# A change to a kernel

A Trainium2 kernel in raw Bass. Each change is traced through the code before it is run; then its result is given, and at the end why.

## The inputs

From the reference program:

~~~python
D_MODEL = 1024
BATCH = 1
SEQ = 512
DEPTH = 2
CONV_CH = D_MODEL // 2
CONV_WIDTH = 31
SGU_CH = D_MODEL // 2
SGU_GROUPS = 8
SGU_GROUP_CH = SGU_CH // SGU_GROUPS
SGU_CHUNK = 128
EVEN_IN = 2 * CONV_CH + 2 * SGU_CH
ATTN_GROUPS = ((128, 1), (512, 4), (2048, 16))
N_ATTN_GROUPS = len(ATTN_GROUPS)
HEADS_PER_GROUP = 8
HEAD_DIM = 128
ATTN_WIDTH = HEADS_PER_GROUP * HEAD_DIM
ODD_IN = N_ATTN_GROUPS * 3 * ATTN_WIDTH
ATTN_BLOCK = 128
ROT_DIM = HEAD_DIM // 4
ROPE_THETA = 500000.0
FFN_HIDDEN = ((-(-8 * D_MODEL // 3) + 255) // 256) * 256
N_EVEN = (DEPTH + 1) // 2
N_ODD = DEPTH // 2
DN_ALPHA = (2.0 * DEPTH) ** 0.25
DN_BETA = (8.0 * DEPTH) ** -0.25
LN_EPS = 1e-5
kernel_name = 'hybrid_conv_sgu_dilated_attn_deepnorm'
_drawn_inputs = setup_inputs
def setup_inputs(seed: int = 0) -> dict:
    key = jax.random.key(seed)
    ks = jax.random.split(key, 20)
    f32 = jnp.float32
    def nrm(k, shape, scale):
        return jax.random.normal(k, shape, f32) * scale
    x = jax.random.normal(ks[0], (BATCH, SEQ, D_MODEL), f32)
    positions = jnp.broadcast_to(jnp.arange(SEQ, dtype=jnp.int32), (BATCH, SEQ))
    ev_w_in = nrm(ks[1], (N_EVEN, D_MODEL, EVEN_IN), D_MODEL ** -0.5)
    ev_conv_w = nrm(ks[2], (N_EVEN, CONV_WIDTH, CONV_CH), CONV_WIDTH ** -0.5)
    ev_conv_b = nrm(ks[3], (N_EVEN, CONV_CH), 0.02)
    ev_conv_ln_g = 1.0 + nrm(ks[4], (N_EVEN, CONV_CH), 0.05)
    ev_conv_ln_b = nrm(ks[5], (N_EVEN, CONV_CH), 0.02)
    ev_sgu_ln_g = 1.0 + nrm(ks[6], (N_EVEN, SGU_CH), 0.05)
    ev_sgu_ln_b = nrm(ks[7], (N_EVEN, SGU_CH), 0.02)
    ev_w_spatial = nrm(ks[8], (N_EVEN, SGU_GROUPS, SGU_CHUNK, SGU_CHUNK), SGU_CHUNK ** -0.5)
    ev_b_spatial = 1.0 + nrm(ks[9], (N_EVEN, SGU_GROUPS, SGU_CHUNK), 0.1)
    ev_w_out = nrm(ks[10], (N_EVEN, CONV_CH + SGU_CH, D_MODEL), DN_BETA * (CONV_CH + SGU_CH) ** -0.5)
    od_w_qkv = nrm(ks[11], (N_ODD, D_MODEL, ODD_IN), D_MODEL ** -0.5)
    od_w_out = nrm(ks[12], (N_ODD, ATTN_WIDTH, D_MODEL), DN_BETA * ATTN_WIDTH ** -0.5)
    ffn_w_gate = nrm(ks[13], (DEPTH, D_MODEL, FFN_HIDDEN), D_MODEL ** -0.5)
    ffn_w_up = nrm(ks[14], (DEPTH, D_MODEL, FFN_HIDDEN), D_MODEL ** -0.5)
    ffn_w_down = nrm(ks[15], (DEPTH, FFN_HIDDEN, D_MODEL), DN_BETA * FFN_HIDDEN ** -0.5)
    ln_g = 1.0 + nrm(ks[16], (DEPTH, 2, D_MODEL), 0.05)
    ln_b = nrm(ks[17], (DEPTH, 2, D_MODEL), 0.02)
    return {'x': x, 'positions': positions,
            'ev_w_in': ev_w_in, 'ev_conv_w': ev_conv_w, 'ev_conv_b': ev_conv_b,
            'ev_conv_ln_g': ev_conv_ln_g, 'ev_conv_ln_b': ev_conv_ln_b,
            'ev_sgu_ln_g': ev_sgu_ln_g, 'ev_sgu_ln_b': ev_sgu_ln_b,
            'ev_w_spatial': ev_w_spatial, 'ev_b_spatial': ev_b_spatial, 'ev_w_out': ev_w_out,
            'od_w_qkv': od_w_qkv, 'od_w_out': od_w_out,
            'ffn_w_gate': ffn_w_gate, 'ffn_w_up': ffn_w_up, 'ffn_w_down': ffn_w_down,
            'ln_g': ln_g, 'ln_b': ln_b}
def setup_inputs(seed=0):
    import zlib
    import numpy as np
    out = dict(_drawn_inputs(seed))
    spreads = {}
    factors = {'ev_conv_b': 8.0,
     'ev_conv_ln_g': 6.241,
     'ev_conv_ln_b': 25.919,
     'ev_sgu_ln_g': 8.0,
     'ev_sgu_ln_b': 43.976,
     'ev_b_spatial': 3.469}
    for name, (base, spread) in spreads.items():
        noise = np.random.default_rng([zlib.crc32(name.encode()), seed]).standard_normal(out[name].shape)
        drawn = base * np.exp(spread * noise) if base else spread * noise
        out[name] = __import__('jax').numpy.asarray(drawn.astype(out[name].dtype))
    for name, factor in factors.items():
        out[name] = (out[name] * factor).astype(out[name].dtype)
    return out
~~~

## The kernel

This version passes the check below. Parts that the changes do not touch are left out, as marked.

~~~python
from contextlib import ExitStack
import numpy as np
import concourse.bass as bass
from concourse import mybir
F32 = mybir.dt.float32
F32R = mybir.dt.float32r
I32 = mybir.dt.int32
ACT = mybir.ActivationFunctionType
ALU = mybir.AluOpType
AXX = mybir.AxisListType.X
P = 128
D_MODEL = 1024
SEQ = 512
TILES = SEQ // P
# ... lines 15 to 23 left out
ROT = DH // 4
ROPE_THETA = 500000.0
NG = 3
DIL = 4
FFN = 2816
KF = FFN // P
# ... lines 30 to 32 left out
MASKED = -3.0e38
SHIFT_TILES = TILES - 1
SCALED_PARTS = 5
SLAB = 1024
RING = 4
N_IN, N_OUT, N_UP, N_DOWN, N_ATT = 16, 8, 2 * KF, KF, 72
# ... lines 39 to 41 left out
S_DOWN0 = S_UP0 + N_UP
S_ATT = S_DOWN0 + N_DOWN
# ... lines 44 to 50 stand in the diff
V_SLABS = NG * 4
TURN_SLABS = QK_SLABS + V_SLABS
BLOCKS_A = 2 * TILES - 1
BLOCKS = BLOCKS_A + 2 * TILES
PLAIN_TILES = 2
UNITS = KF - PLAIN_TILES
HALF = SEQ // 2
WARM_PRODUCTS = 10
KH = KD // 2
HT_FIRST = 3
HT_RING = 9
# ... lines 62 to 64 left out
MT = P // DIL
# ... lines 66 to 78 left out
    own = np.where(row >= col, 0.0, MASKED)
# ... lines 80 to 86 left out
    half = ROT // 2
# ... lines 88 to 91 left out
def trunk(nc, x, positions, ev_w_in, ev_conv_w, ev_conv_b, ev_conv_ln_g, ev_conv_ln_b, ev_sgu_ln_g,
# ... lines 93 to 95 left out
    with ctx:
        def sb(name, shape, dt=F32, scope=ctx):
            return scope.enter_context(nc.sbuf_tensor(name, shape, dt))
        def sem(name):
            return ctx.enter_context(nc.semaphore(name))
# ... lines 101 to 104 left out
        w_stage = [stage[:, j, :] for j in range(RING)]
        w_hi = [sb(f"w_hi{j}", [P, SLAB], F32R) for j in range(RING)]
        w_lo = [sb(f"w_lo{j}", [P, SLAB], F32R) for j in range(RING)]
# ... lines 108 to 123 left out
        pq = ctx.enter_context(nc.psum_tensor("pq", [P, 8, 512], F32))
# ... lines 125 to 140 left out
        with ExitStack() as s:
            ht = sb("ht", [P, KF, SEQ], F32, s)
            hr_hi = sb("hr_hi", [P, HT_FIRST, SEQ], F32R, s)
            hr_lo = sb("hr_lo", [P, HT_FIRST, SEQ], F32R, s)
            xs_hi = sb("xs_hi", [P, 3, KH, HALF], F32R, s)
            xs_lo = sb("xs_lo", [P, 3, KH, HALF], F32R, s)
            sums = sb("sums", [P, 3, SEQ], F32, s)
            gate = sb("gate", [P, 2, SEQ], F32, s)
# ... lines 149 to 152 left out
            def ht_rows(k):
                slot = k % HT_RING
                if slot < HT_FIRST:
                    return hr_hi[:, slot, :], hr_lo[:, slot, :]
# ... lines 157 to 162 stand in the diff
            pos_i = ones[:, :].bitcast(I32)
        with ExitStack() as s:
# ... lines 165 to 180 left out
            m_den = sb("m_den", [P, QUAD, TILES], F32, s)
# ... lines 182 to 187 stand in the diff
        w_loaded = [sem(f"w_loaded{j}") for j in range(RING)]
        w_hi_ready = sem("w_hi_ready")
        w_lo_ready = sem("w_lo_ready")
        w_used = sem("w_used")
# ... lines 192 to 234 left out
        acc_done = sem("acc_done")
# ... lines 236 to 261 left out
        s12_lo_set = sem("s12_lo_set")
        s3_lo_set = sem("s3_lo_set")
        d_lo_set = sem("d_lo_set")
        a1_used = sem("a1_used")
        s12_used = sem("s12_used")
        s3_used = sem("s3_used")
        p3_done = sem("p3_done")
        d_used = sem("d_used")
# ... lines 270 to 277 left out
        gate_set = sem("gate_set")
# ... lines 279 to 284 stand in the diff
        near_done = sem("near_done")
# ... lines 286 to 321 left out
        def plain(slab):
            return slab - sum(min(max(slab - up - RING, 0), N_UP - RING) for up in (S_UP0, S_UP1))
# ... lines 324 to 369 left out
        def head_rows(head):
            t_hi, t_lo = (ot_hi, ot_lo) if head < QUAD else (xt_hi, xt_lo)
# ... lines 372 to 374 left out
        class Link:
            def __init__(self, eng, which):
                self.eng, self.sem, self.n = eng, which, 0
            def mark(self, ins):
                ins.then_inc(self.sem, 1)
                self.n = self.n + 1
# ... lines 381 to 386 stand in the diff
            def cols(w, c):
# ... lines 388 to 390 left out
            def rows(w, k):
                return chunks(w)[:, k:k + 1, :]
# ... lines 393 to 404 left out
            if S_ATT <= slab < S_OUT1:
                turn, n = divmod(slab - S_ATT, TURN_SLABS)
                if n < QK_SLABS:
                    return cols(od_w_qkv[0], (n // 2 % NG * 3 + n % 2) * HEADS + turn * QUAD + n // (2 * NG))
                g, a = divmod(n - QK_SLABS, 4)
                return square(od_w_qkv[0], 2 * a, (g * 3 + 2) * HEADS * DH + turn * QUAD * DH)
            if S_DOWN0 <= slab < S_ATT:
# ... lines 412 to 419 stand in the diff
            def load_view(slab, turns, view):
                slot = slab % RING
                behind_units = [(up // S_UP1, slab - up - N_UP) for up in (S_UP0, S_UP1)
                                if up + N_UP <= slab < up + N_UP + RING]
                if behind_units:
                    layer, j = behind_units[0]
# ... lines 426 to 432 stand in the diff
            def load_ln(e, layer, which):
                if e:
                    sp.wait_ge(x_normed, 2 * SHIFT_TILES * e)
                    sp.wait_ge(x_normed_end, 2 * e)
                if e == 2:
                    sp.wait_ge(qk_set, HEADS * NG)
# ... lines 439 to 441 left out
            sp.dma_start(ident[:, :], ident_in).then_inc(ident_loaded, 16)
            for i in range(TILES):
                sp.dma_start(x_res[:, i, :], x[0, i * P:(i + 1) * P, :]).then_inc(x_loaded[i], 16)
# ... lines 445 to 465 left out
            def load_up(first, layer):
# ... lines 467 to 471 left out
                with sp.Fori(2, N_UP // RING) as t:
                    for j in range(RING):
                        slot = (first + j) % RING
# ... lines 475 to 498 stand in the diff
            for half in range(2):
                cols = slice(half * 512, (half + 1) * 512)
                sp.wait_ge(x_normed_end, 2 * 3 + half + 1)
                sp.dma_start(out[0, SHIFT_TILES * P:SEQ, cols], x_res[:, SHIFT_TILES, cols]).then_inc(out_stored, 16)
            sp.wait_ge(out_stored, 16 * (TILES + 1))
        @block.gpsimd
        def _(pool):
# ... lines 506 to 508 left out
            def split_low(slab, turns=0):
                pool.wait_ge(w_hi_ready, plain(slab) + 1 + RING * turns)
                pool.tensor_tensor(w_lo[slab % RING][:, :], w_stage[slab % RING][:, :],
                                   w_hi[slab % RING][:, :].bitcast(F32), ALU.subtract).then_inc(w_lo_ready, 1)
# ... lines 513 to 517 left out
            def norm(e, following):
                if e < 3:
                    split_low(following)
                add_shift(e, 0)
                add_shift(e, 1)
                if e < 3:
                    split_low(following + 1)
                add_shift(e, 2)
                if e < 3:
                    split_low(following + 2)
                    if e in (0, 2):
                        keep_x(e, following)
                    else:
                        split_low(following + 3)
# ... lines 532 to 559 left out
            def feed_forward(down, e):
                with pool.Fori(0, N_DOWN // RING) as t:
                    for j in range(RING):
                        split_low(down + j, t)
# ... lines 564 to 577 stand in the diff
                pe.wait_ge(w_lo_ready, plain(slab) + 1 + RING * turns)
            def columns(slab, bank, tiles=(0, TILES)):
                hi, lo = (w[slab % RING][:, :].rearrange("p (k n) -> p k n", n=P) for w in (w_hi, w_lo))
# ... lines 581 to 591 left out
            def columns_behind_norm(first, banks, e):
                pe.wait_ge(xt_set, 2 * TILES * (e + 1) + 4)
                for j, bank in enumerate(banks):
                    slab_ready(first + j)
                    columns(first + j, bank, (0, 2))
                    if j == 1:
                        turn_x(e + 1, 2)
                        turn_x(e + 1, 3)
# ... lines 600 to 611 stand in the diff
                    if e and i < SHIFT_TILES:
                        pe.wait_ge(x_normed, 2 * ((e - 1) * SHIFT_TILES + i) + half + 1)
                    elif e:
# ... lines 615 to 746 left out
            def finish_tiles(e, slab, rows):
                for j in range(3):
                    slab_ready(slab + j)
                for i in range(TILES):
                    for j, (t_hi, t_lo) in enumerate(rows):
                        last = both_halves(slab + j, t_hi, t_lo, i, False, j == 2)
                        if i == TILES - 1:
                            last.then_inc(w_used, 1)
                            if j < 2 and e < 3:
                                turn_x(e + 1, j)
                    if i < TILES - 1:
                        last.then_inc(acc_done, 1)
            for k in range(CC):
                pe.wait_ge(mixlo_set, CC + k + 1)
# ... lines 761 to 766 stand in the diff
                b11 = [t[:, 0:KH, lo_half] for t in (xt_hi, xt_lo)]
# ... lines 768 to 771 left out
                def block_product(bank, slot, half, x_block, first):
                    if slot is None:
                        hi, lo = (half_chunks(t[:, 0, 2 * half:2 * half + 2, :].rearrange("p k n -> p (k n)"))
                                  for t in (xs_hi, xs_lo))
                    else:
                        hi, lo = (half_chunks(w[(up + slot) % RING][:, half * 512:(half + 1) * 512]) for w in (w_hi, w_lo))
                    o = bank[:, lo_half]
                    for k in range(KH):
                        pe.matmul(o, hi[:, k, :], x_block[0][:, k, :], start=(first and k == 0), stop=False,
                                  skip_group_check=True)
# ... lines 782 to 830 left out
                columns(up + 3, 5).then_inc(w_used, 1)
# ... lines 832 to 843 left out
                difference(last, last % 2)
# ... lines 845 to 850 stand in the diff
                        pe.wait_ge(hid_set, done + KF - 1)
                        whole_rows(down, *ht_rows(0), first=True, banks_read=(hid_set, done + KF))
                    else:
                        whole_rows(down + k, *ht_rows(k))
                pe.wait_ge(ht_set, done + KF)
# ... lines 856 to 998 left out
        def _(act):
            def split_high(slab, turns=0):
                act.wait_ge(w_loaded[slab % RING], 16 * (slab // RING + 1) + 16 * turns)
                behind_units = [(up // S_UP1, slab - up - N_UP) for up in (S_UP0, S_UP1)
                                if up + N_UP <= slab < up + N_UP + RING]
                if behind_units:
                    layer, j = behind_units[0]
# ... lines 1006 to 1018 stand in the diff
                    if e == 1:
                        squares, values_in = ht[:, 2 * i:2 * i + 2, :], tile_banks(i)
# ... lines 1021 to 1043 left out
                def split(j):
                    if e < 3:
                        split_high(following + j)
# ... lines 1047 to 1060 stand in the diff
                root(2)
                split(1)
# ... lines 1063 to 1157 left out
            def feed_forward(layer, up, down, e):
# ... lines 1159 to 1204 left out
                def keep_q2(u, par):
                    act.wait_ge(q2_done, base + u + 1)
                    act.wait_ge(hid_set, done + u + 1)
                    act.activation(gate[:, par, 0:HALF], unit_banks(par)[1][:, 0:HALF], ACT.Copy).then_inc(q2_kept_set, 1)
                def keep_z(u, par, static=None):
# ... lines 1210 to 1212 left out
                    act.activation(z_kept[:, :], unit_banks(par)[2][:, 0:HALF], ACT.Copy).then_inc(z_kept_set, 1)
                def unit_gate(u, par):
                    act.wait_ge(c12_set, base + u + 1)
                    act.activation(gate[:, par, :], gate[:, par, :], ACT.Silu).then_inc(gate_set, 1)
                def high_ht(k):
                    act.wait_ge(hid_set, done + k + 1)
                    if k >= HT_RING:
                        act.wait_ge(w_used, plain(down + k - HT_RING) + 1)
# ... lines 1221 to 1226 stand in the diff
                    keep_q2(u + 1, 1 - par)
                    if static is None or static < UNITS - 2:
# ... lines 1229 to 1231 left out
                    if static == UNITS - 2:
# ... lines 1233 to 1239 stand in the diff
                high_a1(0, 0, 0)
                high_x(2, xs_hi[:, 1, :, :], x_v, -1.0)
# ... lines 1242 to 1246 left out
                act.wait_ge(w_used, plain(up) + RING)
# ... lines 1248 to 1253 left out
                with act.Fori(0, (UNITS - 4) // 2) as t:
                    for j in range(2):
                        unit_step(2 * t + 1 + j, 1 - j)
# ... lines 1257 to 1262 stand in the diff
                high_ht(2)
                unit_gate(last, last % 2)
                split_high(down + 3)
# ... lines 1266 to 1396 left out
        def _(dve):
            link = Link(dve, dve_link)
            def x_low(e, i):
                for half in range(2):
                    n = 2 * TILES * e + 2 * i + half + 1
                    dve.wait_ge(xt_hi_set, n)
# ... lines 1403 to 1410 stand in the diff
                summed = halves(x_res[:, i, :]) if final_tile(e, i) else banks
                link.mark(dve.scalar_tensor_tensor(out=summed, in0=halves(x_res[:, i, :]), scalar=ALPHA, in1=banks,
                                                   op0=ALU.mult, op1=ALU.subtract if e % 2 else ALU.add,
# ... lines 1414 to 1417 left out
            def norm_gain(e, i):
# ... lines 1419 to 1429 left out
                dve.scalar_tensor_tensor(out=banks, in0=banks, scalar=neg_mean[:, i:i + 1], in1=halves(norm_g[:, :]),
                                         op0=ALU.add, op1=ALU.mult).then_inc(x_gained, 1)
# ... lines 1432 to 1434 left out
            def norm_end(e, i):
# ... lines 1436 to 1439 left out
                for half in range(2):
# ... lines 1441 to 1456 stand in the diff
                norm_gain(e, 2)
                norm_scale(e, 2)
                norm_in(e, 3)
                norm_gain(e, 3)
                norm_end(e, 3)
                low(2)
                low(3)
# ... lines 1464 to 1621 left out
            def feed_forward(layer, up, e):
# ... lines 1623 to 1700 left out
                def corner_22(u, par):
# ... lines 1702 to 1704 left out
                    dve.tensor_tensor(bank_u[:, HALF:SEQ], bank_u[:, 0:HALF], z_kept[:, :], ALU.add).then_inc(c22_set, 1)
                def corner_12(u, par):
                    dve.wait_ge(p3_done, base + u + 1)
                    dve.tensor_tensor(gate[:, par, HALF:SEQ], u_kept[:, par, :], unit_banks(par)[2][:, 0:HALF], ALU.add
                                      ).then_inc(c12_set, 1)
                def unit_hidden(u, par):
                    dve.wait_ge(gate_set, done + PLAIN_TILES + u + 1)
                    dve.wait_ge(c22_set, base + u + 1)
                    dve.wait_ge(d_used, base + u + 1)
                    dve.tensor_tensor(ht[:, bass.ds(u + PLAIN_TILES, 1), :].rearrange("p a n -> p (a n)"),
                                      unit_banks(par)[0], gate[:, par, :], ALU.mult).then_inc(hid_set, 1)
                def low_ht(k):
# ... lines 1717 to 1722 stand in the diff
                    low_s12(u + 1)
# ... lines 1724 to 1729 left out
                    if more:
                        sum31(u + 2, par, None if static is None else static + 2)
# ... lines 1732 to 1738 stand in the diff
                    unit_hidden(u, par)
# ... lines 1740 to 1757 left out
                with dve.Fori(0, (UNITS - 4) // 2) as t:
                    for j in range(2):
                        unit_step(2 * t + 1 + j, 1 - j)
# ... lines 1761 to 1766 stand in the diff
                for k in range(2, KF):
                    low_ht(k)
                    if layer == 0 and k in (8, 9, 10, 11):
# ... lines 1770 to 1925 left out
~~~

## The check

Each version is built for the chip and then run in the instruction-level simulator with its race detector on. The run must end, and the outputs must be finite and agree with the reference within bounds. A version can fail by a data race, a semaphore race, a deadlock, NaN or inf, wrong values, a read of memory that it has not written, or a refusal by the build. The simulator fills memory that was never written with NaN and refuses most reads of bytes that still belong to an earlier tile.

## Change 1, to the kernel above

~~~diff
--- before.py
+++ after.py
@@ -44,7 +44,14 @@
 S_OUT1 = S_ATT + N_ATT
 S_UP1 = S_OUT1 + N_OUT
 S_DOWN1 = S_UP1 + N_UP
-N_SLABS = S_DOWN1 + N_DOWN
+PAIRS = KF // 2
+FRONT_ROWS = 2
+SUM4_SLABS = (PAIRS + 1) // 2
+S_REST = S_DOWN1 + 2 * PAIRS
+S_SUM4 = S_REST + FRONT_ROWS
+S_ROWS = S_SUM4 + SUM4_SLABS
+N_SLABS = S_ROWS + PAIRS - FRONT_ROWS
+OP_SLOTS = 4
 QUAD = 4
 TURNS = HEADS // QUAD
 QK_SLABS = QUAD * NG * 2
@@ -157,6 +164,19 @@
                 n, half = divmod(slot - HT_FIRST, 2)
                 chunks = slice(2 * half, 2 * half + 2)
                 return tuple(t[:, n, chunks, :].rearrange("p k n -> p (k n)") for t in (xs_hi, xs_lo))
+            def pair_blocks(j):
+                return ht[:, 2 * j:2 * j + 2, :].rearrange("p a (b n) -> p (a b) n", n=HALF)
+            def pair_sums(j):
+                return sums[:, :, :].rearrange("p a n -> p (a n)").rearrange("p (s b n) -> p s b n", s=2, n=HALF)[:, j % 2, :, :]
+            def op_slot(slot):
+                if slot == 0:
+                    return tuple(t[:, 0:2, :].rearrange("p a n -> p (a n)") for t in (hr_hi, hr_lo))
+                return tuple(t[:, (1, 0, 2)[slot - 1], :, :].rearrange("p k n -> p (k n)") for t in (xs_hi, xs_lo))
+            def op_pair(j):
+                return op_slot(j % OP_SLOTS)
+            def op_row(m):
+                half = slice((m % 2) * 512, (m % 2) * 512 + 512)
+                return tuple(t[:, half] for t in op_slot((PAIRS - OP_SLOTS + m // 2) % OP_SLOTS))
             x_r1, x_v, x_t4, x_t3 = (ht_room(10 + 2 * n, 2) for n in range(4))
             x_kept = ht_room(18, 4)
             rot_tmp = gate[:, 0, :].rearrange("p (n t) -> p n t", n=4)
@@ -182,6 +202,7 @@
             m_fac = sb("m_fac", [P, QUAD, TILES], F32, s)
             fac_tok = sb("fac_tok", [P, TILES, QUAD], F32, s)
             fac_far = sb("fac_far", [P, DIL, QUAD], F32, s)
+            t_rows = nc.dram_tensor("t_rows", (2 * PAIRS + SUM4_SLABS, P, SLAB), F32, kind="Internal").ap()
             v_rows = nc.dram_tensor("v_rows", (TURNS, SEQ, QUAD * DH), F32, kind="Internal").ap()
             far_rows = nc.dram_tensor("far_rows", (TURNS, SEQ * 2 * QUAD), F32, kind="Internal").ap()
             fac_rows = nc.dram_tensor("fac_rows", (TURNS, SEQ * QUAD), F32, kind="Internal").ap()
@@ -279,6 +300,16 @@
         hid_set = sem("hid_set")
         hthi_set = sem("hthi_set")
         ht_set = sem("ht_set")
+        t_copied = sem("t_copied")
+        t_two = sem("t_two")
+        t_three = sem("t_three")
+        t_four = sem("t_four")
+        h_sum_set = sem("h_sum_set")
+        op_hi_set = sem("op_hi_set")
+        op_lo_set = sem("op_lo_set")
+        m_done = sem("m_done")
+        m5_kept_set = sem("m5_kept_set")
+        corner_set = sem("corner_set")
         qk_copied = sem("qk_copied")
         qk_set = sem("qk_set")
         rot_read = sem("rot_read")
@@ -381,6 +412,15 @@
                 return self.n
             def wait(self, value=None):
                 self.eng.wait_ge(self.sem, self.n if value is None else value)
+        def row_blocks(slab):
+            if S_SUM4 <= slab < S_ROWS:
+                q = slab - S_SUM4
+                return ht[:, 4 * q + 1:min(4 * q + 4, KF):2, 0:HALF]
+            return pair_blocks(row_pair(slab))[:, 0:4:3, :]
+        def slab_width(slab):
+            return SLAB // 2 if slab == S_ROWS - 1 else SLAB
+        def row_pair(slab):
+            return slab - S_REST if slab < S_SUM4 else slab - S_ROWS + FRONT_ROWS
         def slab_view(slab):
             def chunks(w):
                 return w.rearrange("(k p) n -> p k n", p=P)
@@ -412,8 +452,12 @@
                 return rows(ffn_w_down[0], slab - S_DOWN0)
             if S_OUT1 <= slab < S_UP1:
                 return rows(od_w_out[0], slab - S_OUT1)
-            if slab >= S_DOWN1:
-                return rows(ffn_w_down[1], slab - S_DOWN1)
+            if S_DOWN1 <= slab < S_REST:
+                return t_rows[slab - S_DOWN1].unsqueeze(1)
+            if S_SUM4 <= slab < S_ROWS:
+                return t_rows[2 * PAIRS + slab - S_SUM4][:, 0:slab_width(slab)].unsqueeze(1)
+            if slab >= S_REST:
+                return rows(ffn_w_down[1], 2 * row_pair(slab) + 1)
             raise ValueError("this slab is addressed in its loop")
         @block.sync
         def _(sp):
@@ -426,7 +470,7 @@
                     sp.wait_ge(d_lo_set if j % 2 else s4_set, layer * UNITS + UNITS - 1 + j // 2)
                 elif slab >= RING:
                     sp.wait_ge(w_lo_ready, plain(slab - RING) + 1 + RING * turns)
-                dst = w_stage[slot][:, :].rearrange("p (k n) -> p k n", k=view.shape[1])
+                dst = w_stage[slot][:, 0:slab_width(slab)].rearrange("p (k n) -> p k n", k=view.shape[1])
                 sp.dma_start(dst, view).then_inc(w_loaded[slot], 16)
             def load(slab):
                 load_view(slab, 0, slab_view(slab))
@@ -475,24 +519,26 @@
                         sp.wait_ge(d_lo_set if j % 2 else s4_set, base + 2 * t - 3 + j // 2)
                         sp.dma_start(w_stage[slot].rearrange("p (k n) -> p k n", n=P),
                                      gate_up[j % 2][:, :, 2 * t + j // 2, :]).then_inc(w_loaded[slot], 16)
-            def load_down(first, layer, e):
+            def load_down(first, layer, e, end):
+                if layer:
+                    sp.wait_ge(t_four, 16 * PAIRS)
                 load(first)
                 load(first + 1)
                 load_ln(e, layer, 1)
-                for slab in range(first + 2, first + N_DOWN):
+                for slab in range(first + 2, end):
                     load(slab)
             load_up(S_UP0, 0)
             for q in range(TILES):
                 sp.dma_start(pos_i[q * ROT:(q + 1) * ROT], positions[:, q * P:(q + 1) * P].partition_broadcast(ROT)
                              ).then_inc(rot_loaded, 16)
-            load_down(S_DOWN0, 0, 1)
+            load_down(S_DOWN0, 0, 1, S_ATT)
             for slab in range(S_ATT, S_OUT1):
                 load(slab)
             load_ln(2, 1, 0)
             for slab in range(S_OUT1, S_UP1):
                 load(slab)
             load_up(S_UP1, 1)
-            load_down(S_DOWN1, 1, 3)
+            load_down(S_DOWN1, 1, 3, N_SLABS)
             for i in range(SHIFT_TILES):
                 sp.wait_ge(x_normed, 2 * (3 * SHIFT_TILES + i + 1))
                 sp.dma_start(out[0, i * P:(i + 1) * P, :], x_res[:, i, :]).then_inc(out_stored, 16)
@@ -564,14 +610,41 @@
                 for slab in range(down + N_DOWN // RING * RING, down + N_DOWN):
                     split_low(slab)
                 norm(e, down + N_DOWN)
+            def block_sums(j, step):
+                left, right = slice(0, 512), slice(512, SLAB)
+                upper, lower = (ffn_w_down[1][(2 * j + n) * P:(2 * j + n + 1) * P, :] for n in range(2))
+                both, own = t_rows[2 * j], t_rows[2 * j + 1]
+                four = t_rows[2 * PAIRS + j // 2][:, (j % 2) * 512:(j % 2) * 512 + 512]
+                if step == 0:
+                    pool.dma_start(own, upper).then_inc(t_copied, 16)
+                elif step == 1:
+                    pool.dma_start(both.rearrange("p (a n) -> p a n", a=2),
+                                   lower[:, right].unsqueeze(1).broadcast_to([P, 2, 512])).then_inc(t_copied, 16)
+                    pool.dma_start(four, lower[:, left]).then_inc(t_copied, 16)
+                elif step == 2:
+                    pool.wait_ge(t_copied, 48 * (j + 1))
+                    pool.dma_start(both.rearrange("p (a n) -> p a n", a=2),
+                                   upper[:, right].unsqueeze(1).broadcast_to([P, 2, 512]), accum_op=ALU.add
+                                   ).then_inc(t_two, 16)
+                elif step == 3:
+                    pool.dma_start(own[:, right], upper[:, left], accum_op=ALU.add).then_inc(t_two, 16)
+                elif step == 4:
+                    pool.wait_ge(t_two, 32 * (j + 1))
+                    pool.dma_start(both[:, left], upper[:, left], accum_op=ALU.add).then_inc(t_three, 16)
+                else:
+                    pool.wait_ge(t_three, 16 * (j + 1))
+                    pool.dma_start(four, both[:, left], accum_op=ALU.add).then_inc(t_four, 16)
             feed_forward(S_DOWN0, 1)
-            with pool.Fori(0, N_ATT // RING - 1) as t:
-                for j in range(RING):
-                    split_low(S_ATT + RING + j, t)
+            for n, slab in enumerate(range(S_ATT + RING, S_OUT1)):
+                split_low(slab)
+                if n < 6 * PAIRS:
+                    block_sums(*divmod(n, 6))
             for slab in range(S_OUT1, S_UP1):
                 split_low(slab)
             norm(2, S_UP1)
-            feed_forward(S_DOWN1, 3)
+            for slab in range(S_DOWN1, S_DOWN1 + RING):
+                split_low(slab)
+            norm(3, N_SLABS)
         @block.tensor
         def _(pe):
             def slab_ready(slab, turns=0):
@@ -600,12 +673,12 @@
                 pe.wait_ge(xt_set, 2 * TILES * (e + 2))
                 for j, bank in enumerate(banks):
                     columns(first + j, bank, (2, TILES)).then_inc(w_used, 1)
-            def tokens(slab, base, width, bank, t_hi, t_lo, tile, first, end):
+            def tokens(slab, base, width, bank, t_hi, t_lo, tile, first, end, resumed=False):
                 hi, lo = (w[slab % RING][:, base:base + width] for w in (w_hi, w_lo))
                 o = bank[:, 0:width]
-                pe.matmul(o, t_hi[:, tile * P:(tile + 1) * P], hi, start=first, stop=False)
-                pe.matmul(o, t_hi[:, tile * P:(tile + 1) * P], lo, start=False, stop=False)
-                return pe.matmul(o, t_lo[:, tile * P:(tile + 1) * P], hi, start=False, stop=end)
+                pe.matmul(o, t_hi[:, tile * P:(tile + 1) * P], hi, start=first, stop=False, skip_group_check=resumed)
+                pe.matmul(o, t_hi[:, tile * P:(tile + 1) * P], lo, start=False, stop=False, skip_group_check=resumed)
+                return pe.matmul(o, t_lo[:, tile * P:(tile + 1) * P], hi, start=False, stop=end, skip_group_check=resumed)
             def turn_x(e, i):
                 for half in range(2):
                     bank = turn_bank(e, i, half)
@@ -761,6 +834,78 @@
                 if k == 0:
                     whole_rows(S_OUT0 + 4, mix_hi[:, 0, :], mix_lo[:, 0, :])
             finish_tiles(0, S_OUT0 + 5, [(mix_hi[:, row, :], mix_lo[:, row, :]) for row in (1, 2, 3)])
+            def down_by_blocks(down, done):
+                def product(slab, side, t_hi, t_lo, part, tile, right, first=False, end=False, resumed=False):
+                    cols = slice(part * HALF, (part + 1) * HALF)
+                    for r in range(2):
+                        last = tokens(slab, 512 * side, 512, pq[:, 2 * (tile + r) + right, :], t_hi[:, cols], t_lo[:, cols],
+                                      r, first, end, resumed)
+                    return last
+                for j in range(PAIRS):
+                    both, own = down + 2 * j, down + 2 * j + 1
+                    op, first, end = op_pair(j), j == 0, j == PAIRS - 1
+                    def by_three(): return product(both, 0, *op, 2, 0, 1, first, end)
+                    def by_two(): return product(both, 1, *op, 0, 0, 0, first, end)
+                    def by_own(): return product(own, 0, *op, 3, 2, 0, first, end)
+                    def by_own_two(): return product(own, 1, *op, 1, 2, 1, first, end)
+                    slab_ready(both)
+                    pe.wait_ge(op_lo_set, 2 * j + 1)
+                    if not end:
+                        by_three()
+                        by_two().then_inc(w_used, 1)
+                        slab_ready(own)
+                        pe.wait_ge(op_lo_set, 2 * j + 2)
+                        if first:
+                            pe.wait_ge(hid_set, done + KF)
+                        by_own()
+                        by_own_two().then_inc(w_used, 1)
+                        continue
+                    slab_ready(own)
+                    pe.wait_ge(op_lo_set, 2 * j + 2)
+                    by_own()
+                    by_own_two().then_inc(m_done, 1)
+                    by_three().then_inc(m_done, 1)
+                    by_two().then_inc(w_used, 2)
+                def rows_ready(slab):
+                    slab_ready(slab)
+                    pe.wait_ge(op_lo_set, 2 * PAIRS + slab - S_REST + 1)
+                def plain_rows(slab):
+                    rows_ready(slab)
+                    if slab == S_REST:
+                        pe.wait_ge(corner_set, 1)
+                    op = op_row(slab - S_REST)
+                    product(slab, 0, *op, 1, 2, 0, resumed=True)
+                    if slab == S_REST:
+                        pe.wait_ge(corner_set, 2)
+                    product(slab, 1, *op, 0, 2, 1, resumed=True).then_inc(w_used, 1)
+                for slab in range(S_REST, S_SUM4):
+                    plain_rows(slab)
+                pe.wait_ge(corner_set, 4)
+                for slab in range(S_SUM4, S_ROWS):
+                    rows_ready(slab)
+                    t_hi, t_lo = op_row(slab - S_REST)
+                    if slab < S_ROWS - 1:
+                        product(slab, 0, t_hi, t_lo, 0, 0, 0, resumed=True)
+                        product(slab, 1, t_hi, t_lo, 1, 0, 0, resumed=True).then_inc(w_used, 1)
+                        continue
+                    for r in range(2):
+                        last = tokens(slab, 0, 512, pq[:, 2 * r, :], t_hi, t_lo, r, False, True, True)
+                        last.then_inc(w_used if r else acc_done, 1)
+                for slab in range(S_ROWS, N_SLABS - 3):
+                    plain_rows(slab)
+                for slab in range(N_SLABS - 3, N_SLABS):
+                    rows_ready(slab)
+                for r in range(2):
+                    for slab in range(N_SLABS - 3, N_SLABS):
+                        t_hi, t_lo = op_row(slab - S_REST)
+                        for side in range(2):
+                            part = slice((1 - side) * HALF, (2 - side) * HALF)
+                            last = tokens(slab, 512 * side, 512, pq[:, 2 * (2 + r) + side, :], t_hi[:, part], t_lo[:, part],
+                                          r, False, slab == N_SLABS - 1, True)
+                        if r:
+                            last.then_inc(w_used, 1)
+                    if r == 0:
+                        last.then_inc(acc_done, 1)
             def feed_forward(layer, up, down, e):
                 done, base = layer * KF, layer * UNITS
                 lo_half, hi_half = slice(0, HALF), slice(HALF, SEQ)
@@ -845,6 +990,10 @@
                 remainder_21(last - 1, 1 - last % 2)
                 remainder_12(last, last % 2, None)
                 remainder_21(last, last % 2, None)
+                if layer:
+                    pe.wait_ge(hid_set, done + KF - 1)
+                    down_by_blocks(down, done)
+                    return
                 for k in range(KF - 3):
                     pe.wait_ge(ht_set, done + k + 1)
                     if k == 0:
@@ -1006,13 +1155,15 @@
                     act.wait_ge((a1_used, s12_used, s3_used, d_used)[j], (layer + 1) * UNITS - (j == 3))
                 elif slab >= RING:
                     act.wait_ge(w_used, plain(slab - RING) + 1 + RING * turns)
-                act.activation(w_hi[slab % RING][:, :], w_stage[slab % RING][:, :], ACT.Copy).then_inc(w_hi_ready, 1)
+                width = slab_width(slab)
+                act.activation(w_hi[slab % RING][:, 0:width], w_stage[slab % RING][:, 0:width], ACT.Copy
+                               ).then_inc(w_hi_ready, 1)
             def x_high(e, i):
                 for half in range(2):
                     act.wait_ge(xt_turned, 2 * TILES * e + 2 * i + half + 1)
                     act.activation(x_columns(e, xt_hi, half, i), x_turned(e, turn_bank(e, i, half)[:, :]), ACT.Copy
                                    ).then_inc(xt_hi_set, 1)
-            def norm(e, following):
+            def norm(e, following, between=None):
                 def squares_of(i):
                     n = e * TILES + i
                     act.wait_ge(row_summed, n + 1)
@@ -1047,14 +1198,20 @@
                 split(0)
                 squares_of(0)
                 root(0)
+                if between:
+                    between(0)
                 scale(0)
                 squares_of(1)
                 root(1)
+                if between:
+                    between(1)
                 if e == 3:
                     act.wait_ge(x_scaled, SCALED_PARTS * e + 2)
                     act.wait_ge(ln_loaded[e], 32)
                     act.activation(tile_banks(0), halves(norm_g[:, :]), ACT.Copy).then_inc(gain_copied, 1)
                 scale(1)
+                if between:
+                    between(2)
                 high(0)
                 squares_of(2)
                 high(1)
@@ -1221,6 +1378,30 @@
                     elif k >= HT_FIRST:
                         act.wait_ge(d_used, base + UNITS)
                     act.activation(ht_rows(k)[0], ht[:, k, :], ACT.Copy).then_inc(hthi_set, 1)
+                def high_sums(j):
+                    act.wait_ge(h_sum_set, 3 * j + 2)
+                    if j >= OP_SLOTS:
+                        act.wait_ge(w_used, plain(down + 2 * (j - OP_SLOTS) + 1) + 1)
+                    elif j == 1:
+                        act.wait_ge(s12_used, base + UNITS)
+                    elif j:
+                        act.wait_ge(d_used, base + UNITS)
+                    act.activation(op_pair(j)[0][:, 0:3 * HALF].rearrange("p (b n) -> p b n", n=HALF), pair_sums(j), ACT.Copy
+                                   ).then_inc(op_hi_set, 1)
+                def high_own(j):
+                    act.wait_ge(hid_set, done + 2 * j + 1)
+                    act.activation(op_pair(j)[0][:, 3 * HALF:4 * HALF], pair_blocks(j)[:, 1, :], ACT.Copy
+                                   ).then_inc(op_hi_set, 1)
+                def high_row(slab):
+                    split_high(slab)
+                    m = slab - S_REST
+                    if m < 2 * OP_SLOTS:
+                        act.wait_ge(w_used, plain(down + 2 * (PAIRS - OP_SLOTS + m // 2) + 1) + 1)
+                    else:
+                        act.wait_ge(w_used, plain(slab - 2 * OP_SLOTS) + 1)
+                    src = row_blocks(slab)
+                    act.activation(op_row(m)[0][:, 0:src.shape[1] * HALF].rearrange("p (b n) -> p b n", n=HALF), src, ACT.Copy
+                                   ).then_inc(op_hi_set, 1)
                 def unit_step(u, par, static=None):
                     high_d(u, par, static)
                     high_s12(u + 1)
@@ -1233,7 +1414,8 @@
                         high_d(u + 1, 1 - par, static + 1)
                     keep_u(u + 1, 1 - par)
                     if static == UNITS - 2:
-                        high_ht(0)
+                        if not layer:
+                            high_ht(0)
                         split_high(down)
                     unit_gate(u, par)
                 high_x(1, xs_hi[:, 0, :, :], x_r1)
@@ -1257,6 +1439,31 @@
                 for u in range(UNITS - 3, UNITS - 1):
                     unit_step(u, u % 2, u)
                 last = UNITS - 1
+                if layer:
+                    high_sums(0)
+                    split_high(down + 1)
+                    high_own(0)
+                    unit_gate(last, last % 2)
+                    split_high(down + 2)
+                    split_high(down + 3)
+                    high_sums(1)
+                    high_own(1)
+                    for j in range(2, PAIRS):
+                        split_high(down + 2 * j)
+                        split_high(down + 2 * j + 1)
+                        high_sums(j)
+                        high_own(j)
+                    for slab in range(S_REST, S_SUM4):
+                        high_row(slab)
+                    act.wait_ge(m_done, 1)
+                    act.activation(gate[:, :, :], pq[:, 5:8:2, :], ACT.Copy).then_inc(m5_kept_set, 1)
+                    for slab in range(S_SUM4, S_ROWS + 3):
+                        high_row(slab)
+                    def between(n):
+                        for slab in ((S_ROWS + 3,), (S_ROWS + 4,), range(S_ROWS + 5, N_SLABS))[n]:
+                            high_row(slab)
+                    norm(e, N_SLABS, between)
+                    return
                 high_ht(1)
                 split_high(down + 1)
                 split_high(down + 2)
@@ -1403,8 +1610,10 @@
                     dve.tensor_tensor(x_columns(e, xt_lo, half, i), x_turned(e, turn_bank(e, i, half)[:, :]),
                                       x_columns(e, xt_hi, half, i).bitcast(F32), ALU.subtract).then_inc(xt_set, 1)
             def norm_in(e, i):
-                if i < TILES - 1:
-                    dve.wait_ge(acc_done, e * (TILES - 1) + i + 1)
+                if e == 3 and i == 1:
+                    dve.wait_ge(w_used, plain(S_ROWS))
+                elif i < TILES - 1:
+                    dve.wait_ge(acc_done, e * (TILES - 1) + i + (e < 3 or i == 0))
                 else:
                     dve.wait_ge(w_used, plain((S_UP0, S_ATT, S_UP1, N_SLABS)[e]))
                 banks = tile_banks(i)
@@ -1441,16 +1650,22 @@
                     cols = slice(half * 512, (half + 1) * 512)
                     dve.scalar_tensor_tensor(out=x_res[:, i, cols], in0=tile_banks(1 if e == 3 else i)[:, half, :], scalar=rstd[:, i:i + 1],
                                              in1=norm_b[:, cols], op0=ALU.mult, op1=ALU.add).then_inc(x_normed_end, 1)
-            def norm(e):
+            def norm(e, between=None):
                 def low(i):
                     if e < 3:
                         x_low(e + 1, i)
                 norm_in(e, 0)
+                if between:
+                    between(0)
                 norm_gain(e, 0)
                 norm_scale(e, 0)
                 norm_in(e, 1)
+                if between:
+                    between(1)
                 norm_gain(e, 1)
                 norm_scale(e, 1)
+                if between:
+                    between(2)
                 norm_in(e, 2)
                 low(0)
                 low(1)
@@ -1717,6 +1932,93 @@
                     dve.wait_ge(hthi_set, done + k + 1)
                     hi, lo = ht_rows(k)
                     dve.tensor_tensor(lo, ht[:, k, :], hi.bitcast(F32), ALU.subtract).then_inc(ht_set, 1)
+                def low_slab(slab):
+                    width = slab_width(slab)
+                    dve.wait_ge(w_hi_ready, plain(slab) + 1)
+                    dve.wait_ge(w_lo_ready, plain(slab))
+                    dve.tensor_tensor(w_lo[slab % RING][:, 0:width], w_stage[slab % RING][:, 0:width],
+                                      w_hi[slab % RING][:, 0:width].bitcast(F32), ALU.subtract).then_inc(w_lo_ready, 1)
+                def sums_of(j):
+                    blocks, room = pair_blocks(j), pair_sums(j)
+                    dve.wait_ge(hid_set, done + 2 * j + 2)
+                    if j < 2:
+                        dve.wait_ge(s3_lo_set, base + UNITS)
+                        dve.wait_ge(s12_lo_set, base + UNITS)
+                    else:
+                        dve.wait_ge(op_lo_set, 2 * (j - 2) + 1)
+                    dve.tensor_tensor(room[:, 0:2, :], blocks[:, 1:3, :], blocks[:, 0:1, :].broadcast_to([P, 2, HALF]),
+                                      ALU.subtract).then_inc(h_sum_set, 1)
+                    dve.wait_ge(h_sum_set, 3 * j + 1)
+                    dve.tensor_tensor(room[:, 2, :], room[:, 1, :], blocks[:, 1, :], ALU.add).then_inc(h_sum_set, 1)
+                def fourth_sum(j):
+                    blocks, room = pair_blocks(j), pair_sums(j)
+                    dve.wait_ge(h_sum_set, 3 * j + 2)
+                    dve.tensor_tensor(blocks[:, 0, :], blocks[:, 3, :], room[:, 2, :], ALU.subtract).then_inc(h_sum_set, 1)
+                def low_sums(j):
+                    hi, lo = (t[:, 0:3 * HALF].rearrange("p (b n) -> p b n", n=HALF) for t in op_pair(j))
+                    dve.wait_ge(op_hi_set, 2 * j + 1)
+                    dve.tensor_tensor(lo, pair_sums(j), hi.bitcast(F32), ALU.subtract).then_inc(op_lo_set, 1)
+                def low_own(j):
+                    hi, lo = (t[:, 3 * HALF:4 * HALF] for t in op_pair(j))
+                    dve.wait_ge(op_hi_set, 2 * j + 2)
+                    dve.tensor_tensor(lo, pair_blocks(j)[:, 1, :], hi.bitcast(F32), ALU.subtract).then_inc(op_lo_set, 1)
+                def low_row(slab):
+                    low_slab(slab)
+                    m = slab - S_REST
+                    src = row_blocks(slab)
+                    hi, lo = (t[:, 0:src.shape[1] * HALF].rearrange("p (b n) -> p b n", n=HALF) for t in op_row(m))
+                    if slab < S_SUM4 or slab >= S_ROWS:
+                        dve.wait_ge(h_sum_set, 3 * (row_pair(slab) + 1))
+                    dve.wait_ge(op_hi_set, 2 * PAIRS + m + 1)
+                    dve.tensor_tensor(lo, src, hi.bitcast(F32), ALU.subtract).then_inc(op_lo_set, 1)
+                def corners(n):
+                    left, right = ((pq[:, 4 * b + side:4 * b + side + 3:2, :] for b in (1, 0)) for side in range(2))
+                    (c11, c21), (c12, c22) = left, right
+                    if n == 0:
+                        dve.wait_ge(m_done, 2)
+                        dve.tensor_tensor(c22, c11, c22, ALU.subtract).then_inc(corner_set, 1)
+                    elif n == 1:
+                        dve.wait_ge(corner_set, 1)
+                        dve.wait_ge(m5_kept_set, 1)
+                        dve.scalar_tensor_tensor(out=c12, in0=c22, scalar=-1.0, in1=c12, op0=ALU.mult, op1=ALU.subtract
+                                                 ).then_inc(corner_set, 1)
+                    elif n == 2:
+                        dve.wait_ge(w_used, plain(S_REST))
+                        dve.wait_ge(corner_set, 1)
+                        dve.tensor_tensor(c21, c21, c22, ALU.add).then_inc(corner_set, 1)
+                    else:
+                        dve.wait_ge(corner_set, 3)
+                        dve.scalar_tensor_tensor(out=c22, in0=c21, scalar=-1.0, in1=gate[:, :, :], op0=ALU.mult,
+                                                 op1=ALU.subtract).then_inc(corner_set, 1)
+                def down_by_blocks():
+                    sums_of(1)
+                    low_own(0)
+                    corner_12(last, last % 2)
+                    unit_hidden(last, last % 2)
+                    fourth_sum(0)
+                    low_sums(1)
+                    low_own(1)
+                    fourth_sum(1)
+                    sums_of(2)
+                    for j in range(2, PAIRS):
+                        low_slab(S_DOWN1 + 2 * j)
+                        fourth_sum(j)
+                        if j < PAIRS - 1:
+                            sums_of(j + 1)
+                        low_slab(S_DOWN1 + 2 * j + 1)
+                        low_sums(j)
+                        low_own(j)
+                    for slab in range(S_REST, S_SUM4):
+                        low_row(slab)
+                    for n in range(4):
+                        corners(n)
+                    for slab in range(S_SUM4, S_ROWS + 3):
+                        low_row(slab)
+                    def between(n):
+                        for slab in ((S_ROWS + 3,), (S_ROWS + 4,), range(S_ROWS + 5, N_SLABS))[n]:
+                            low_row(slab)
+                    dve.wait_ge(corner_set, 4)
+                    norm(3, between)
                 def unit_step(u, par, static=None):
                     sum4(u + 1, 1 - par)
                     low_d(u, par)
@@ -1732,7 +2034,8 @@
                         sum2(u + 2, par)
                     else:
                         low_d(u + 1, 1 - par, static + 1)
-                        low_ht(0)
+                        if not layer:
+                            low_ht(0)
                     corner_12(u, par)
                     if not more:
                         corner_22(u + 1, 1 - par)
@@ -1761,6 +2064,11 @@
                 for u in range(UNITS - 3, UNITS - 1):
                     unit_step(u, u % 2, u)
                 last = UNITS - 1
+                if layer:
+                    sums_of(0)
+                    low_sums(0)
+                    down_by_blocks()
+                    return
                 low_ht(1)
                 corner_12(last, last % 2)
                 unit_hidden(last, last % 2)
~~~

### Trace

1. Hunks in order.
 - Constants: KF=22, so PAIRS=11, SUM4_SLABS=6, S_REST=S_DOWN1+22, S_SUM4=S_DOWN1+24, S_ROWS=S_DOWN1+30, N_SLABS=S_DOWN1+39.
 - `pair_blocks`, `pair_sums`, `op_slot`, `op_row`: views of `ht`, `sums`, `hr_*`, `xs_*`.
 - `t_rows`: DRAM, 28 x 128 x 1024.
 - Ten new semaphores.
 - `slab_view`, `slab_width`, `load_down`: the second down projection reads `t_rows` and odd weight rows.
 - Pool: `block_sums` runs accumulating DMAs during attention; only four low splits remain for S_DOWN1.
 - PE: `tokens` gains `resumed`; `down_by_blocks` uses banks 0 to 7.
 - ACT: `high_sums`, `high_own`, `high_row`, and a copy of banks 5 and 7 to `gate`.
 - DVE: `low_slab`, `sums_of`, `fourth_sum`, `low_*`, `corners`, and `norm` with `between`.

2. DRAM sums. The Pool loop covers S_ATT+4 to S_OUT1, which is 68 slabs, and 6*11=66 steps fit. Pair 0 issues three copies, and step 2 waits `t_copied` 48. Steps 2 and 3 write disjoint rows (`both`, `own[:, right]`), and step 4 waits `t_two` 32. Step 5 waits `t_three` 16. For pair 10 the values are 528, 352 and 176. Each wait asks for every increment issued so far, so no partial count can meet it. The Trainium skill's DMA page warns that an accumulate beside another access loses a write, and that only the full completion count orders DMAs; these waits meet that. SP waits `t_four` 176 before the first load. Closed.

3. Contents. Let U and L be weight rows 2j and 2j+1, with B11,B12 the halves of U and B21,B22 the halves of L. Then `both` = [B11+B12+B22, B12+B22], `own` = [B11, B11+B12], and `four` = the sum of all four. The blocks of `ht` are b0,b1 (row 2j, early and late tokens) and b2,b3 (row 2j+1). The sums are b1-b0, b2-b0 and b2-b0+b1, and then b0 becomes b3-(b2-b0+b1).

4. Products after eleven pairs:
 - `by_two`: tile 0, right 0, so banks 0,2 hold M2=(b1-b0)(B12+B22).
 - `by_three`: banks 1,3 hold M3=(b2-b0+b1)(B11+B12+B22).
 - `by_own`: banks 4,6 hold Mo=b1*B11.
 - `by_own_two`: banks 5,7 hold M5=(b2-b0)(B11+B12).
 Only j=0 has `first`. Each bank hosts one group and later matmuls resume without it. The PSUM page says that a VectorE write leaves the bits alone, so a resumed matmul adds onto the corner values. Closed.

5. Needed result. Late tokens, left: Mo+b3*B21, which needs no correction. Late, right: banks 5,7 must become M3-Mo-M5, to which `plain_rows` adds (b3-b2+b0-b1)*B22, giving b1*B12+b3*B22. Early, left: banks 0,2 must become M2+Mo-M3, plus b2*four. Early, right: banks 1,3 must become M3-Mo-M5-M2. With c11=4,6, c21=0,2, c12=5,7, c22=1,3, the four corner instructions give exactly this: c22=Mo-M3; c12=-c22-M5; c21=M2+c22; c22=-c21-M5. The algebra is right if the names bind to those banks.

6. Do they? The line is `left, right = ((pq[:, 4 * b + side:4 * b + side + 3:2, :] for b in (1, 0)) for side in range(2))`. The outer expression yields generators, not tuples. The inner body reads `side` only when consumed, and consumption occurs in the next statement, `(c11, c21), (c12, c22) = left, right`. Unpacking `left, right` has already advanced the outer generator to its end, so the shared `side` is 1 for both. Hence `left` yields `pq[:, 5:8:2, :]` and `pq[:, 1:4:2, :]`, and `right` yields the same two. So c11 and c12 are both banks 5,7, while c21 and c22 are both banks 1,3. Nothing such as `tuple(...)` forces the inner generator early, unlike `op_slot`.

7. Values with that binding. n=0: banks 1,3 = M5-M3. n=1: banks 5,7 = -(M5-M3)-M5 = M3-2*M5 instead of M3-Mo-M5. n=2: banks 1,3 = 2*(M5-M3). n=3: banks 1,3 = 2*(M3-M5)-M5. Banks 0,2 keep M2 and never receive Mo-M3. Three quarters of the down projection are wrong by terms as large as the products. The later `norm(3)` normalises finite values, so the result is finite and far off.

8. Does the aliasing also create a race? n=0 waits `m_done` 2 and now reads banks 5,7, while ACT, after `m_done` 1, copies `pq[:, 5:8:2, :]` into `gate`. Nothing orders the two reads. The PSUM page says that ACT and DVE reads of one bank at once collide on silicon. Both are reads, so no bytes conflict; a report from the simulator is possible but not shown. n=1 writes 5,7 only after `m5_kept_set` 1. n=2 writes 1,3 after n=1 reads them on the same DVE queue, without a completion wait; the vector page speaks only of a stale read after a write. This is a weaker possibility.

9. Operand buffers. Pair j reuses slot j%4 after `w_used` plain(down+2(j-4)+1)+1. For m=0, `op_row` uses slot 3 after pair 7; for m=6, slot 2 after pair 10, whose increment is 2. For m=8 the wait is on slab-8, on the same slot. The `sums` halves alternate, and `sums_of(j)` waits `op_lo_set` 2(j-2)+1, which is low_sums(j-2). Closed.

10. Weight low parts. `low_slab` for S_DOWN1+4 waits `w_lo_ready` plain(slab), so Pool's four splits come first. Its write to `w_lo` follows ACT's `w_used` wait for slab-4 through `w_hi_ready`. The last sum slab uses width 512 on load, high, low and `tokens`; `ht[:, 21:22:2]` is one row. Closed.

11. Startup progress. DVE `sums_of(0)` lets ACT `high_sums(0)` run, then `low_sums(0)`, `sums_of(1)` and `low_own(0)` after `high_own(0)`. `corner_12` lets `unit_gate(last)` run, then `unit_hidden` raises `hid_set` to done+22, which PE awaits before `by_own`. ACT's `high_sums(1)` needs `sums_of(1)`, already issued. No cycle.

12. Norm counts. For e=3, `acc_done` wants 10 for i=0 and 11 for i=2, matching the two late increments. Tile 1 waits `w_used` plain(S_ROWS), raised by the r=1 sum product. Tile 3 waits plain(N_SLABS). Tiles 0 and 1 lie in banks 0 to 3 while PE writes 4 to 7. Closed.

13. Weighing. The certain fault on every schedule is the late-bound `side` in `corners`, which makes four names refer to two bank pairs. The unordered ACT and DVE reads of banks 5,7 are only a possible earlier report. The forecast is finite but wrong output.

Verdict before the run: it gives wrong values (chance of passing: 5 in 100).

### Result

The version was refused by the build.

~~~text
AssertionError: tensor_tensor: in0 and in1 cannot both be in PSUM; an instruction reads at most one non-scalar input from PSUM (copy one to SBUF first)
  line 2216, in _: feed_forward(1, S_UP1, 3)
  line 2070, in feed_forward: down_by_blocks()
  line 2014, in down_by_blocks: corners(n)
  line 1979, in corners: dve.tensor_tensor(c22, c11, c22, ALU.subtract).then_inc(corner_set, 1)
~~~

## Trying a fix

The message refuses line 1979, `dve.tensor_tensor(c22, c11, c22, ALU.subtract)`: every corner name is a `pq` view, so both inputs are PSUM. `corners(1)` and `corners(2)` repeat the slip; `corners(3)` reads `gate` from SBUF. The change's in-place corner algebra set it off. A repair needs Mo in SBUF: ACT, already keeping M5, can copy banks 4 and 6 into `sums`, free after pair 10, and their difference with M3 can stay there. Two faults stand behind it. Step 6 found the late `side`; lists bind it. And `sums_of(1)` runs before `fourth_sum(0)`: the count goes 2, then 3, while DVE waits `h_sum_set` for 4, which only DVE raises. Moving `fourth_sum(0)` ahead restores the 3-per-pair count.

~~~diff
--- before.py
+++ after.py
@@ -180,4 +180,5 @@
             x_r1, x_v, x_t4, x_t3 = (ht_room(10 + 2 * n, 2) for n in range(4))
             x_kept = ht_room(18, 4)
+            corner_room = sums[:, 0:2, :]
             rot_tmp = gate[:, 0, :].rearrange("p (n t) -> p n t", n=4)
             pos_i = ones[:, :].bitcast(I32)
@@ -1458,4 +1459,7 @@
                     act.wait_ge(m_done, 1)
                     act.activation(gate[:, :, :], pq[:, 5:8:2, :], ACT.Copy).then_inc(m5_kept_set, 1)
+                    act.wait_ge(h_sum_set, 3 * PAIRS)
+                    act.wait_ge(op_lo_set, 2 * PAIRS - 1)
+                    act.activation(corner_room, pq[:, 4:7:2, :], ACT.Copy).then_inc(m5_kept_set, 1)
                     for slab in range(S_SUM4, S_ROWS + 3):
                         high_row(slab)
@@ -1973,18 +1977,17 @@
                     dve.tensor_tensor(lo, src, hi.bitcast(F32), ALU.subtract).then_inc(op_lo_set, 1)
                 def corners(n):
-                    left, right = ((pq[:, 4 * b + side:4 * b + side + 3:2, :] for b in (1, 0)) for side in range(2))
-                    (c11, c21), (c12, c22) = left, right
+                    (c11, c21), (c12, c22) = [[pq[:, 4 * b + side:4 * b + side + 3:2, :] for b in (1, 0)] for side in range(2)]
                     if n == 0:
                         dve.wait_ge(m_done, 2)
-                        dve.tensor_tensor(c22, c11, c22, ALU.subtract).then_inc(corner_set, 1)
+                        dve.wait_ge(m5_kept_set, 2)
+                        dve.tensor_tensor(corner_room, corner_room, c22, ALU.subtract).then_inc(corner_set, 1)
                     elif n == 1:
                         dve.wait_ge(corner_set, 1)
-                        dve.wait_ge(m5_kept_set, 1)
-                        dve.scalar_tensor_tensor(out=c12, in0=c22, scalar=-1.0, in1=c12, op0=ALU.mult, op1=ALU.subtract
+                        dve.scalar_tensor_tensor(out=c12, in0=corner_room, scalar=-1.0, in1=c12, op0=ALU.mult, op1=ALU.subtract
                                                  ).then_inc(corner_set, 1)
                     elif n == 2:
                         dve.wait_ge(w_used, plain(S_REST))
                         dve.wait_ge(corner_set, 1)
-                        dve.tensor_tensor(c21, c21, c22, ALU.add).then_inc(corner_set, 1)
+                        dve.tensor_tensor(c21, c21, corner_room, ALU.add).then_inc(corner_set, 1)
                     else:
                         dve.wait_ge(corner_set, 3)
@@ -1992,9 +1995,9 @@
                                                  op1=ALU.subtract).then_inc(corner_set, 1)
                 def down_by_blocks():
+                    fourth_sum(0)
                     sums_of(1)
                     low_own(0)
                     corner_12(last, last % 2)
                     unit_hidden(last, last % 2)
-                    fourth_sum(0)
                     low_sums(1)
                     low_own(1)
~~~

Each corner instruction now has one PSUM input, and the four names bind to four bank pairs. `m5_kept_set` 2 orders both ACT copies before `corners(0)`, and `corner_set` 1 still holds PE off banks 4 and 6. The sums go 1, 2, 3, 4, 5, so `sums_of(1)` passes its wait. The new risks are a left-out use of `sums` and a race in the long hand-over of operands, which no earlier run reached. A pass is more likely than not. Chance of passing: 66 in 100.

The patched version passed the check.

The run confirms that the patch cures the refusal and that the whole set passes, though the patched version was not run on a chip. No run tested the list binding or the move of `fourth_sum(0)` alone. The repair did not strictly need Mo in SBUF: a copy of M3 would also give `corners(0)` one PSUM input, provided that the difference stays in SBUF for `corners(1)` and `corners(2)`. The patch gives up an overlap: `corners(0)` now waits for both ACT copies. ACT's wait on `op_lo_set` is more than needed, since PE waits for 22 before the first `m_done`.

## Why change 1 failed

A VectorE instruction may take at most one tensor input from PSUM, as the Trainium skill's PSUM page says. The kernel's older corners obey it through ACT copies: `corner_22` adds `z_kept` to a bank slice. The startup fault has its own rule: an engine works through its queue in order, so a wait that only a later instruction of that queue can satisfy never ends.

On a chip. The build refuses this version, so no program exists and nothing reaches a chip.

The trace in hindsight. The algebra of step 5 holds, but the trace stopped there and took the four corner instructions to be legal on VectorE, of which three are not. The memory of each input was printed, so the limit of one PSUM input could have been applied there.

The binding in steps 6 and 7 is read soundly by Python's rules, but the weighing in step 13 made it the deciding fault. Either binding leaves two PSUM inputs, so the refusal comes first; the numerical effect was not run.

The race suspected in step 8 belongs to the aliased names. In the patched version `corners(0)` starts only after both ACT copies have completed, so it overlaps neither.

Step 11 was wrong to find no block at startup. It followed the hand-overs between DVE, ACT and PE but did not count `h_sum_set` inside `sums_of(1)`. By the printed waits this version would have deadlocked there had it been built.

To carry over. When a change combines matmul results on VectorE, list the memory of each tensor input of every new VectorE instruction, as well as checking the algebra; two tensor inputs from PSUM are refused, whether they are slices of one tensor or not. Then count each wait of an engine on its own semaphore in issue order, the first passes included.
